# A change to a kernel

A Trainium2 kernel in raw Bass. Each change is traced through the code before it is run; then its result is given, and at the end why.

## The inputs

From the reference program:

~~~python
D_MODEL = 2048
BATCH = 1
SEQ = 512
DEPTH = 2
DEC_BATCH = 1
DEC_SEQ = 32
PAST_LEN = 256
CHUNK = 64
N_MIXERS = 2
N_HEADS = 16
HEAD_DIM = D_MODEL // N_HEADS
N_ATTN = (DEPTH + 1) // 2
N_HGRN = DEPTH // 2
Q_BLOCK = 128
SUB_CHUNK = 16
N_PROJ = 4
EPS = 1e-6
LB_FLOOR = 1e-30
kernel_name = 'stickbreak_hgrn2_streaming_step'
_drawn_inputs = setup_inputs
def setup_inputs(seed: int = 0) -> dict:
    key = jax.random.key(seed)
    ks = jax.random.split(key, 13)
    nrm = jax.random.normal
    scale = D_MODEL ** -0.5
    return {
        'x_prompt': nrm(ks[0], (BATCH, SEQ, D_MODEL), jnp.float32),
        'x_sample': nrm(ks[1], (DEC_BATCH, DEC_SEQ, D_MODEL), jnp.float32),
        'cache_k': nrm(ks[2], (N_ATTN, DEC_BATCH, PAST_LEN, N_HEADS, HEAD_DIM), jnp.float32),
        'cache_v': nrm(ks[3], (N_ATTN, DEC_BATCH, PAST_LEN, N_HEADS, HEAD_DIM), jnp.float32),
        'state_hgrn': 0.5 * nrm(ks[4], (N_HGRN, DEC_BATCH, N_HEADS, HEAD_DIM, HEAD_DIM), jnp.float32),
        'norm_w': 1.0 + 0.02 * nrm(ks[5], (DEPTH, D_MODEL), jnp.float32),
        'w_in': scale * nrm(ks[6], (DEPTH, D_MODEL, N_PROJ * D_MODEL), jnp.float32),
        'w_out': scale * nrm(ks[7], (DEPTH, D_MODEL, D_MODEL), jnp.float32),
        'q_norm_w': 1.0 + 0.02 * nrm(ks[8], (N_ATTN, HEAD_DIM), jnp.float32),
        'k_norm_w': 1.0 + 0.02 * nrm(ks[9], (N_ATTN, HEAD_DIM), jnp.float32),
        'hgrn_norm_w': 1.0 + 0.02 * nrm(ks[10], (N_HGRN, HEAD_DIM), jnp.float32),
        'hgrn_lb': 0.5 * nrm(ks[11], (N_HGRN, D_MODEL), jnp.float32),
    }
def setup_inputs(seed=0):
    import zlib
    import numpy as np
    out = dict(_drawn_inputs(seed))
    spreads = {}
    factors = {'state_hgrn': 3.916, 'q_norm_w': 22.056, 'hgrn_norm_w': 5.002}
    for name, (base, spread) in spreads.items():
        noise = np.random.default_rng([zlib.crc32(name.encode()), seed]).standard_normal(out[name].shape)
        drawn = base * np.exp(spread * noise) if base else spread * noise
        out[name] = __import__('jax').numpy.asarray(drawn.astype(out[name].dtype))
    for name, factor in factors.items():
        out[name] = (out[name] * factor).astype(out[name].dtype)
    return out
~~~

## The kernel

This version passes the check below. Parts that the changes do not touch are left out, as marked.

~~~python
from contextlib import ExitStack
import concourse.bass as bass
from concourse import mybir
F32 = mybir.dt.float32
F32R = mybir.dt.float32r
BF16 = mybir.dt.bfloat16
I32 = mybir.dt.int32
ALU = mybir.AluOpType
ACT = mybir.ActivationFunctionType
P = 128
D = 2048
KT = D // P
H = 16
SEQ, SAMPLE, PAST = 512, 32, 256
T = SEQ + SAMPLE
HT = T // 2
NB = SEQ // P
LAST = T - P
SROW = P - SAMPLE
EPS = 1e-6
MASKED = -1e30
LB_FLOOR = 1e-30
LB_TOP = 1.0 - 1e-6
TWO60 = float(2.0 ** 60)
LN_TWO60 = 41.58883083359672
KH = KT // 2
RING = 4
AHEAD = 3
HEAD_HALVES = 8
IN_HALVES = H * HEAD_HALVES
OUT_HALVES = KT * 2
LAYER_HALVES = IN_HALVES + OUT_HALVES
ALL_HALVES = 2 * LAYER_HALVES
LAYER_TILES = LAYER_HALVES // 2
Z_COL = [0, 512, 896, 1152]
Z_LEN = [512, 384, 256, 128]
Z_PAST0, Z_PAST1, Z_NEW = 1280, 1312, 1344
Z_ALL = 1376
LEVELS = [64, 32, 16, 8, 4, 2, 1]
MASK_COL = {m: 64 * i for i, m in enumerate(LEVELS)}
X_CHUNKS = [0, 2, 4, 8, 12, KT]
LAST_SPLIT = [{-1: range(0, 4), 0: [], 1: range(4, 12), 2: [], 3: [], 4: range(12, 15), 5: [], 6: []},
              {-1: range(0, 3), 0: range(3, 6), 1: range(6, 8), 2: range(8, 10), 3: range(10, 12), 4: range(12, 15),
               5: [], 6: []}]
LAST_FILL = [{-1: range(0, 4), 0: [], 1: [4, 5, 6], 2: [7, 8], 3: [9, 10], 4: [11, 12], 5: [13], 6: [14]},
             {-1: range(0, 3), 0: [3, 4], 1: [5, 6], 2: [7, 8], 3: [9], 4: [10, 11], 5: [12], 6: [13, 14]}]
class Chain:
    def __init__(self, eng, sem):
        self.eng, self.sem, self.base, self.n = eng, sem, 0, 0
    def done(self, ins):
        ins.then_inc(self.sem, 1)
        self.n += 1
        return self.n
    def wait(self, mark=None):
        self.eng.wait_ge(self.sem, self.base + (self.n if mark is None else mark))
    def enter(self, i, first, per):
        self.outer, self.first, self.per = self.base + self.n, first, per
        self.base, self.n = i * per + self.outer, 0
    def leave(self, times):
        assert self.n == self.per, (self.n, self.per)
        self.base, self.n = self.outer + self.per * times, 0
def encoder_step(nc, x_prompt, x_sample, cache_k, cache_v, state_hgrn, norm_w, w_in, w_out, q_norm_w, k_norm_w,
                 hgrn_norm_w, hgrn_lb, y_prompt, y_sample, k_prompt, v_prompt, s_prompt, k_sample, v_sample,
                 s_sample):
    x_residual = nc.dram_tensor("x_residual", (KT, P, T), F32, kind="Internal").ap()
    with ExitStack() as ctx:
        def sb(name, shape, dt=F32):
            return ctx.enter_context(nc.sbuf_tensor(name, shape, dt))
        def sem(name):
            return ctx.enter_context(nc.semaphore(name))
# ... lines 71 to 76 left out
        Y = sb("Y", [P, 4, T])
        rstd_x = sb("rstd_x", [P, T])
# ... lines 79 to 92 left out
        WORK = 10208
        work_at = -(-nc.sbuf_base // 32) * 32
        work = ctx.enter_context(nc.sbuf_tensor("work", [P, WORK], F32))
        def work_r(name, at, n):
            return nc.alloc_sbuf_tensor_at(name, [P, n], F32R, offset=work_at + 4 * at)[:]
        psum = ctx.enter_context(nc.psum_tensor("psum", [P, 8, 512], F32))
        acc = [psum[:, 0:2, 0:HT], psum[:, 2:4, 0:HT]]
        M = [psum[:, 4 + i, :] for i in range(4)]
        M01 = psum[:, 4:6, :]
        NORM = [vecs[:, 0:KT], vecs[:, KT:2 * KT]]
        LB_RAW = vecs[:, 32:48]
        WQ, WK, WO = vecs[:, 48:49], vecs[:, 49:50], vecs[:, 50:51]
        LB, ONE_LB, LOG_A, LOG_BA = small[:, 0], small[:, 1], small[:, 2], small[:, 3]
        LB_E, LB_T, LB_R, LB_Q = small[:, 4], small[:, 5], small[:, 6], small[:, 7]
        WQS = small[:, 7, 1:2]
        class Carve:
            def __init__(self):
                self.at = 0
            def __call__(self, n):
                v = work[:, self.at:self.at + n]
                self.at += n
                assert self.at <= WORK, self.at
                return v
# ... lines 116 to 142 left out
        A = c(SEQ + SAMPLE)
        v_nat_r = c(5 * P).rearrange("p (b d) -> p b d", b=5)
        kd_nat = c(5 * P).rearrange("p (b d) -> p b d", b=5)
        S = c(6 * P).rearrange("p (b d) -> p b d", b=6)
# ... lines 147 to 162 left out
        x_in = x_old + x_new + x_more
        XB = len(x_in)
# ... lines 165 to 168 left out
        consts_ready = sem("consts_ready"); pool_chain = sem("pool_chain")
# ... lines 170 to 172 left out
        evacuated = sem("evacuated")
        vecs_turned = sem("vecs_turned"); vecs_ready = sem("vecs_ready")
        x_turned = sem("x_turned"); x_copied = sem("x_copied"); x_scaled = sem("x_scaled")
        x_squared = sem("x_squared"); x_summed = sem("x_summed"); x_stored = [sem("x_stored0"), sem("x_stored1")]
        x_old_loaded = [sem("x_old_loaded0"), sem("x_old_loaded1")]
        rms_summed = sem("rms_summed"); rstd_ready = sem("rstd_ready")
        act_hi_ready = sem("act_hi_ready"); act_lo_ready = sem("act_lo_ready")
        full_ready = sem("full_ready")
        qk_squared = sem("qk_squared"); stage_a = sem("att_sums_and_turns"); qk_rstd = sem("qk_rstd")
        v_copied = sem("v_copied"); past_copied = sem("past_copied")
        qk_normed = sem("qk_normed"); stage_b = sem("att_scores"); k_copied = sem("k_copied")
        soft_log = sem("soft_log"); sp_ready = sem("sp_ready"); stage_c = sem("att_cumulated")
        k_last_copied = sem("k_last_copied"); weights_ready = sem("weights_ready"); stage_d = sem("att_mixed")
        gate_ls = sem("gate_ls"); gate_log = sem("gate_log"); gate_sig = sem("gate_sig"); gate_ready = sem("gate_ready")
        o_ready = sem("o_ready")
# ... lines 188 to 201 left out
        NL = len(LEVELS)
        def added(l, n):
            return n + (l * LAYER_TILES + 4 * H + 1)
        def stored_all(l, b):
            return 16 * len(range(b, KT, (XB, 2)[l]))
        block = ctx.enter_context(nc.Block())
        w_in_v = [w_in[l].rearrange("(kh kt p) c -> kh p kt c", p=P, kt=KH) for l in range(2)]
# ... lines 209 to 215 left out
        def _(sp_eng):
            xp = x_prompt[0].rearrange("(b p) c -> p b c", p=P)
            def half(g, slot, src):
                if not (isinstance(g, int) and g < RING):
                    sp_eng.wait_ge(lo_ready, g - RING + 1)
                sp_eng.dma_start(w_raw[:, slot], src).then_inc(raw_loaded[slot], 16)
            def in_half(l, h, u):
                half(h * HEAD_HALVES + (l * LAYER_HALVES + u), u % RING,
                     w_in_v[l][u % 2][:, :, bass.ds(h * P + (u // 2) * D, P)])
            def load_x(q):
                cols = slice(X_CHUNKS[q] * P, X_CHUNKS[q + 1] * P)
                sp_eng.dma_start(x_nat[:, :, cols], xp[:, :, cols]).then_inc(x_loaded[q], 16)
            sp_eng.dma_start(vec_rows[0:32, :], norm_w.rearrange("l (k p) -> (l k) p", p=P)).then_inc(vec_loaded, 16)
            sp_eng.dma_start(vec_rows[32:48, :], hgrn_lb.rearrange("l (k p) -> (l k) p", p=P)).then_inc(vec_loaded, 16)
            sp_eng.dma_start(vec_rows[48:49, :], q_norm_w).then_inc(vec_loaded, 16)
            sp_eng.dma_start(vec_rows[49:50, :], k_norm_w).then_inc(vec_loaded, 16)
            sp_eng.dma_start(vec_rows[50:51, :], hgrn_norm_w).then_inc(vec_loaded, 16)
            load_x(0)
            sp_eng.dma_start(x_nat_s, x_sample[0]).then_inc(x_s_loaded, 16)
            for u in range(2):
                in_half(0, 0, u)
                load_x(u + 1)
            load_x(3)
            load_x(4)
            for l in range(2):
                if l == 0:
                    sp_eng.wait_ge(x_copied, 10)
                for u in range(2 if l == 0 else 0, HEAD_HALVES):
                    in_half(l, 0, u)
                with sp_eng.Fori(1, H) as h:
                    for u in range(HEAD_HALVES):
                        in_half(l, h, u)
                out0 = l * LAYER_HALVES + IN_HALVES
                def out_pair(i, first, last):
                    for u in range(4):
                        half(i * 4 + (out0 + u), u, w_out_v[l][u // 2][:, :, bass.ds(i * (2 * P) + (u % 2) * P, P)])
                    for par in range(2):
                        if first:
                            if par == 0:
                                sp_eng.wait_ge(qk_normed if l == 0 else r_qk, H)
                            if par == 0:
                                for b, stored in enumerate((x_in_stored, x_stored)[l]):
                                    sp_eng.wait_ge(stored, stored_all(l, b))
                        else:
                            sp_eng.wait_ge(evacuated, added(l, i * 2 + (par - 2)))
                        sp_eng.dma_start(x_old[par], x_residual[bass.ds(i * 2 + par, 1)].rearrange("a p t -> (a p) t")
                                         ).then_inc(x_old_loaded[par], 16)
                out_pair(0, True, False)
                with sp_eng.Fori(1, KT // 2) as i:
                    out_pair(i, False, False)
            sp_eng.wait_ge(v_stored, 32 * H)
            sp_eng.wait_ge(k_stored, 32 * H)
            sp_eng.wait_ge(s_stored, 32 * H)
            for par in range(2):
                sp_eng.wait_ge(y_stored[par], 32 * (KT // 2))
                sp_eng.wait_ge(x_stored[par], 16 * (KT // 2))
        @block.gpsimd
        def _(pool):
# ... lines 274 to 311 left out
            def add_squares(n, squares):
                pool.wait_ge(x_squared, n + 1)
                if not (isinstance(n, int) and n == 0):
                    pool.wait_ge(x_summed, n)
                pool.tensor_tensor(sq_sum, sq_sum, squares, ALU.add).then_inc(x_summed, 1)
# ... lines 317 to 325 left out
        def _(pe):
            def turn(out, in_, n=P, **kw):
                return pe.matmul(out, in_, ident[0:n, 0:n], is_transpose=True, start=True, stop=True, **kw)
            def part(slot, par, ks, wait_act=None, opens=None):
                for k in ks:
                    if wait_act is not None:
                        pe.wait_ge(act_lo_ready, wait_act + k + 1)
                    for n, (w, a) in enumerate(((w_hi, act_hi), (w_hi, act_lo), (w_lo, act_hi))):
                        for j in range(2):
                            mm = pe.matmul(acc[par][:, j, :], w[:, slot, k % KH, :], a[:, k, j * HT:(j + 1) * HT],
                                           start=(k == 0 and n == 0), stop=(k == KT - 1 and n == 2))
                return mm
            def half_ready(g, t, kh):
                pe.wait_ge(lo_ready, g + 1)
                if kh == 0 and not (isinstance(t, int) and t < 2):
                    pe.wait_ge(evacuated, t - 1)
            def half(g, slot, t, par, kh, wait_act=None):
                half_ready(g, t, kh)
                part(slot, par, range(kh * KH, (kh + 1) * KH), wait_act).then_inc(half_done, 1)
            def in_half(l, h, u, wait_act=None):
                half(h * HEAD_HALVES + (l * LAYER_HALVES + u), u % RING, h * 4 + (l * LAYER_TILES + u // 2),
                     (u // 2) % 2, u % 2, wait_act)
# ... lines 348 to 420 left out
            def rec_turn_v(h):
                pe.wait_ge(evacuated, h * 4 + (LAYER_TILES + 3))
                if not (isinstance(h, int) and h == 0):
                    pe.wait_ge(r_ocp, h)
                for b in range(NB):
                    turn(M[3][:, b * P:(b + 1) * P], Y[:, 2, b * P:(b + 1) * P])
                turn(M[2][:, 0:P], Y[:, 2, LAST:T]).then_inc(r_vT, 1)
            def rec_level(h, i, bank):
                m = LEVELS[i]
                pe.wait_ge(r_x, h * NL + (i + 1))
                x = xl[i % 2]
                for b in range(NB):
                    rhs = x[:, b * P:(b + 1) * P].rearrange("p (b j) -> p b j", j=2 * m)[:, :, m:2 * m]
                    mm = pe.matmul(M[bank][:, b * 64:(b + 1) * 64], x[:, b * P:(b + 1) * P], rhs,
                                   start=True, stop=True)
                if m <= SAMPLE // 2:
                    rhs = x[:, SEQ:T].rearrange("p (b j) -> p b j", j=2 * m)[:, :, m:2 * m]
                    mm = pe.matmul(M[bank][:, 256:256 + SAMPLE // 2], x[:, LAST:T], rhs, start=True, stop=True)
                mm.then_inc(r_lev, 1)
# ... lines 440 to 493 left out
            def mixer_stage(l, h, u):
                if l == 0:
                    if u == 1:
                        att_scores(h)
                    elif u == 4:
                        att_cumulated(h)
                    elif u == 6:
                        att_mixed(h)
                else:
                    rec_stage(h, u)
            def first_stage(l, h):
                if l == 0:
                    att_sums_and_turns(h)
                else:
                    rec_turn_v(h)
            pe.wait_ge(ident_ready, 1)
            pe.wait_ge(vec_loaded, 16 * 5)
            turn(M[0][:, 0:51], vec_rows, n=51).then_inc(vecs_turned, 1)
            def start_turn(k):
                if k in X_CHUNKS:
                    pe.wait_ge(x_loaded[X_CHUNKS.index(k)], 16)
                if k == 1:
                    pe.wait_ge(vecs_ready, 1)
                if k >= 3:
                    pe.wait_ge(x_copied, k - 2)
                    pe.wait_ge(x_s_copied, k - 2)
                at = 2 + 2 * (k % 3)
                for b in range(NB):
                    turn(psum[:, at, b * P:(b + 1) * P], x_nat[:, b, k * P:(k + 1) * P])
                if k == 0:
                    pe.wait_ge(x_s_loaded, 16)
                turn(psum[:, at + 1, 0:SAMPLE], x_nat_s[:, k * P:(k + 1) * P], n=SAMPLE).then_inc(x_turned, 1)
            LAG = 3
            for k in range(KT + LAG):
                if k < KT:
                    start_turn(k)
                if k == LAG:
                    half_ready(0, 0, 0)
                if k == LAG + KH:
                    half_ready(1, 0, 1)
                if k >= LAG:
                    mm = part((k - LAG) // KH, 0, [k - LAG], 0)
                    if (k - LAG) % KH == KH - 1:
                        mm.then_inc(half_done, 1)
            def rms_sum(l):
                pe.wait_ge(x_summed, (l + 1) * KT)
                pe.matmul(M[0], ones, sq_sum[:, 0:SEQ], start=True, stop=True)
                pe.matmul(M[1][:, 0:SAMPLE], ones, sq_sum[:, SEQ:T], start=True, stop=True).then_inc(rms_summed, 1)
            for l in range(2):
                for u in range(HEAD_HALVES):
                    if l or u >= 2:
                        in_half(l, 0, u, 2 * l * KT if u < 2 else None)
                    if u == 2:
                        if l == 0:
                            pe.wait_ge(x_copied, KT)
                            pe.wait_ge(x_s_copied, KT)
                            pe.wait_ge(consts_ready, 1)
                        rms_sum(l)
                first_stage(l, 0)
                with pe.Fori(0, H - 1) as h:
                    for u in range(HEAD_HALVES):
                        in_half(l, h + 1, u)
                        mixer_stage(l, h, u)
                    first_stage(l, h + 1)
                g0, t0, w0 = l * LAYER_HALVES + IN_HALVES, l * LAYER_TILES + 4 * H, (2 * l + 1) * KT
                for u in range(-1, 7):
                    if u >= 0:
                        mixer_stage(l, H - 1, u)
                    for k in LAST_FILL[l][u]:
                        for par in range(2):
# ... lines 564 to 566 left out
                            if k == KH - 1:
                                mm.then_inc(half_done, 1)
                for par in range(2):
                    part(2 + par, par, [KT - 1], w0).then_inc(half_done, 1)
                def out_pair(l, i):
                    for u in range(4):
                        half(i * 4 + (l * LAYER_HALVES + IN_HALVES + u), u, i * 2 + (l * LAYER_TILES + 4 * H + u % 2),
                             u % 2, u // 2)
                        if l == 1 and u < 2:
                            turn_y(i * 2 + (u - 2), u)
                def turn_y(n, par):
                    pe.wait_ge(evacuated, added(1, n))
                    if not (isinstance(n, int) and n == 0):
                        pe.wait_ge(y_copied, n)
                    for b in range(NB):
                        turn(M[0][:, b * P:(b + 1) * P], x_new[par][:, b * P:(b + 1) * P])
                    turn(M[1][:, 0:P], x_new[par][:, LAST:T]).then_inc(y_turned, 1)
# ... lines 584 to 589 left out
        def _(act):
            ch = Chain(act, act_chain)
            nc.scalar.preload_act_table_set("natural_log_exp_and_others")
            def func(out, in_, f, **kw):
                return nc.scalar.activation(out, in_, f, **kw)
            def hi(g, slot):
                if not (isinstance(g, int) and g < RING):
                    act.wait_ge(half_done, g - RING + 1)
                act.wait_ge(raw_loaded[slot], raw_count(g, slot))
                func(w_hi[:, slot], w_raw[:, slot], ACT.Copy).then_inc(hi_ready, 1)
            def raw_count(g, slot):
                if isinstance(g, int):
                    return 16 * (g // RING + 1)
                return (g - slot) * 4 + 16
            def split_ahead(l, h, u):
                g = h * HEAD_HALVES + (l * LAYER_HALVES + u + AHEAD)
                hi(g, (u + AHEAD) % RING)
            def act_split(ks):
                for k in ks:
                    func(act_hi[:, k, :], full[:, k, :], ACT.Copy).then_inc(act_hi_ready, 1)
            def att_square(h):
                act.wait_ge(evacuated, h * 4 + 2)
                if not (isinstance(h, int) and h == 0):
                    act.wait_ge(qk_normed, h)
                func(qk_sq, Y[:, 0:2, :], ACT.Square).then_inc(qk_squared, 1)
                func(qk_hi, Y[:, 0:2, :], ACT.Square).then_inc(qk_hi_ready, 1)
            def att_load_past_k(h):
                act.dma_start(past_k, past_k_v[:, :, bass.ds(h, 1), :].rearrange("p b h d -> p b (h d)")).then_inc(past_k_loaded, 16)
            def att_load_past_v(h):
                act.dma_start(past_v, past_v_v[:, :, bass.ds(h, 1), :].rearrange("p b h d -> p b (h d)")).then_inc(past_v_loaded, 16)
# ... lines 620 to 675 left out
            def att_next(h, u):
                if u == 2:
                    act.wait_ge(stage_a, h)
                    att_load_past_k(h)
                elif u == 7:
                    act.wait_ge(stage_d, h)
                    att_square(h)
                    att_load_past_v(h)
            def rec_next(h, u):
                if u == 5:
                    act.wait_ge(evacuated, h * 4 + (LAYER_TILES + 2))
                    ch.done(func(r_tmp, Y[:, 0:2, :], ACT.Abs))
                    ch.wait()
                    ch.done(func(r_tmp, r_tmp, ACT.Exp, scale=-1.0))
                    ch.wait()
                    func(r_tmp, r_tmp, ACT.Ln, bias=one_c[:]).then_inc(r_log, 1)
                elif u == 6:
                    act.wait_ge(r_ls, h + 1)
                    ch.done(func(lse, r_tmp[:, 1], ACT.Abs, bias=LOG_BA[:, bass.ds(h, 1)]))
                    ch.wait()
                    ch.done(func(lse, lse, ACT.Exp, scale=-1.0))
                    ch.wait()
                    func(lse, lse, ACT.Ln, bias=one_c[:]).then_inc(r_lse, 1)
                    func(r_tmp[:, 0], r_tmp[:, 0], ACT.Exp).then_inc(r_sig, 1)
                    act.wait_ge(r_kx, h + 1)
                    func(kk, kk, ACT.Exp).then_inc(r_kexp, 1)
            def level_exp(h, i):
                n = T if LEVELS[i] <= SAMPLE // 2 else SEQ
                act.wait_ge(r_diff, h * NL + (i + 1))
                func(dl[i % 2][:, 0:n], dl[i % 2][:, 0:n], ACT.Exp).then_inc(r_dexp, 1)
# ... lines 706 to 740 left out
            def rec_decays(h):
                level_exp(h, 0)
                act.wait_ge(r_kdx, h + 1)
                func(kd, kd, ACT.Exp).then_inc(r_kde, 1)
                level_exp(h, 1)
                act.wait_ge(r_cum, h + 1)
                func(eb, cum, ACT.Exp).then_inc(r_eb, 1)
            def rec_norm(h):
                act.wait_ge(r_ssq, h + 1)
                act.wait_ge(r_olo, h + 1)
                ch.done(func(o_sq[:, 0:SEQ], M[0], ACT.Ln, scale=1.0 / P, bias=eps[:]))
                ch.done(func(o_sq[:, SEQ:T], M[1][:, 0:SAMPLE], ACT.Ln, scale=1.0 / P, bias=eps[:]))
                ch.wait()
                func(o_sq, o_sq, ACT.Exp, scale=-0.5).then_inc(r_orstd, 1)
            def load_state(h):
                act.dma_start(S[:, 0, :], state_hgrn[0, 0][bass.ds(h, 1)].rearrange("h a b -> (h a) b")).then_inc(s_loaded, 16)
            act.wait_ge(vecs_ready, 1)
            ch.done(func(LB_E, LB_T, ACT.Exp))
            for k in range(KT + 1):
                if k < KT:
                    act.wait_ge(x_turned, k + 1)
                    if k >= XB:
                        act.wait_ge(x_in_stored[k % XB], 16 * (k // XB))
                        act.wait_ge(x_scaled, k - XB + 1)
                        act.wait_ge(x_squared, k - XB + 1)
                    func(x_in[k % XB][:, 0:SEQ], psum[:, 2 + 2 * (k % 3), :], ACT.Copy).then_inc(x_copied, 1)
                if k:
                    act.wait_ge(x_scaled, k)
                    func(act_hi[:, k - 1, :], x_tmp[(k - 1) % 2], ACT.Copy).then_inc(act_hi_ready, 1)
                if k == 1:
                    hi(0, 0)
                if k == 7:
                    hi(1, 1)
                if k < KT:
                    act.wait_ge(x_copied, k + 1)
                    act.wait_ge(x_s_copied, k + 1)
                    act.dma_start(x_residual[k], x_in[k % XB]).then_inc(x_in_stored[k % XB], 16)
                    if k >= 2:
                        act.wait_ge(x_summed, k - 1)
                    func((x_sq, x_sq_b)[k % 2], x_in[k % XB], ACT.Square).then_inc(x_squared, 1)
            hi(2, 2)
            act.wait_ge(vecs_ready, 2)
            ch.done(func(LOG_A, LB_R, ACT.Ln))
            ch.done(func(LOG_BA, ONE_LB, ACT.Ln))
            act.wait_ge(consts_ready, 1)
            def rms(l):
                act.wait_ge(rms_summed, l + 1)
                for b, stored in enumerate((x_in_stored, x_stored)[l]):
                    act.wait_ge(stored, stored_all(l, b))
                if l:
                    act.wait_ge(evacuated, LAYER_TILES)
                ch.done(func(rstd_x[:, 0:SEQ], M[0], ACT.Ln, scale=1.0 / D, bias=eps[:]))
                ch.done(func(rstd_x[:, SEQ:T], M[1][:, 0:SAMPLE], ACT.Ln, scale=1.0 / D, bias=eps[:]))
                ch.wait()
                func(rstd_x[:], rstd_x[:], ACT.Exp, scale=-0.5).then_inc(rstd_ready, 1)
            for l in range(2):
                if l == 1:
                    act.wait_ge(full_ready, KT)
                    act_split(range(2, KT))
                for u in range(HEAD_HALVES):
                    split_ahead(l, 0, u)
                    if u == 2:
                        rms(l)
                        if l == 0:
                            att_load_past_k(0)
                            att_load_past_v(0)
                        else:
                            load_state(0)
                    if l == 0 and u == 7:
                        att_square(0)
                    elif l == 1 and u >= 5:
                        rec_next(0, u)
                if l == 1:
                    rec_decays(0)
                with act.Fori(0, H - 1) as h:
                    ch.enter(h, 0, 10 if l == 0 else 12)
# ... lines 817 to 831 left out
                for u in range(-1, 7):
                    if u == -1:
                        act.wait_ge(half_done, g0)
                        act.wait_ge(o_ready, l * H + H - 1)
                    else:
                        (att_act if l == 0 else rec_act)(H - 1, u)
                    act_split(LAST_SPLIT[l][u])
                    if u == 1:
                        hi(g0 + 3, 3)
                    if u == 4 - l:
                        hi(g0 + 4, 0)
                    if u == 5:
                        hi(g0 + 5, 1)
                if l == 1:
                    rec_norm(H - 1)
                act.wait_ge(o_ready, (l + 1) * H)
                act_split([KT - 1])
                def out_pair(l, i, first=False, last=False):
                    for u in range(4):
                        if not ((first and u < 3) or (last and l == 1 and u + AHEAD >= 4)):
                            hi(i * 4 + (l * LAYER_HALVES + IN_HALVES + u + AHEAD), (u + AHEAD) % RING)
                        if l == 0 and u >= 2:
                            out_tile(i, u - 2, last)
                        if l == 1 and u < 2 and not first:
                            put_y(i - 1, u)
                def out_tile(i, par, last):
                    n = i * 2 + par
                    if last and par:
                        act.wait_ge(half_done, LAYER_HALVES)
                        act.wait_ge(full_ready, 2)
                        act_split(range(0, 2))
                    act.wait_ge(evacuated, added(l, n))
                    func(full[:, bass.ds(n, 1), :].rearrange("p a t -> p (a t)"), x_new[par], ACT.Copy,
                         scale=NORM[1][:, bass.ds(n, 1)]).then_inc(full_ready, 1)
# ... lines 866 to 869 left out
                def put_y(i, par):
                    n = i * 2 + par
                    act.wait_ge(y_turned, n + 1)
                    if not (isinstance(i, int) and i == 0):
                        act.wait_ge(y_stored[par], i * 32)
                    ch.done(func(y_nat[par][:, 0:NB, :], M[0].rearrange("p (b d) -> p b d", b=NB), ACT.Copy))
                    func(y_nat[par][:, 4, :], M[1][:, 0:P], ACT.Copy).then_inc(y_copied, 1)
                    ch.wait()
                    act.wait_ge(y_copied, n + 1)
                    act.dma_start(y_prompt_v[:, :, bass.ds(n * P, P)], y_nat[par][:, 0:NB, :]).then_inc(y_stored[par], 16)
                    act.dma_start(y_sample[0][:, bass.ds(n * P, P)], y_nat[par][SROW:P, 4, :]).then_inc(y_stored[par], 16)
# ... lines 881 to 893 left out
        def _(dve):
            ch = Chain(dve, dve_chain)
            def lo(g, slot):
                dve.wait_ge(hi_ready, g + 1)
                dve.tensor_tensor(w_lo[:, slot], w_raw[:, slot], w_hi[:, slot].bitcast(F32), ALU.subtract
                                  ).then_inc(lo_ready, 1)
            def split_ahead(l, h, u):
                lo(h * HEAD_HALVES + (l * LAYER_HALVES + u + AHEAD), (u + AHEAD) % RING)
            def act_split(base, ks=range(KT)):
                for k in ks:
                    dve.wait_ge(act_hi_ready, base + k + 1)
                    dve.tensor_tensor(act_lo[:, k, :], full[:, k, :], act_hi[:, k, :].bitcast(F32), ALU.subtract
                                      ).then_inc(act_lo_ready, 1)
            def evacuate(l, h, j):
                dve.wait_ge(half_done, h * HEAD_HALVES + (l * LAYER_HALVES + 2 * j + 2))
                if l == 0 and j < 2 and not (isinstance(h, int) and h == 0):
                    dve.wait_ge(qk_normed, h)
                dve.tensor_tensor(Y[:, j, :].rearrange("p (a t) -> p a t", a=2), acc[j % 2],
                                  rstd_x[:].rearrange("p (a t) -> p a t", a=2), ALU.mult).then_inc(evacuated, 1)
            def att_dve(h, u):
                if u == 0:
                    dve.wait_ge(stage_a, h + 1)
                    if not (isinstance(h, int) and h == 0):
                        dve.wait_ge(v_stored, h * 32)
                    ch.done(dve.tensor_copy(v_nat[:, 0:NB, :], M[3].rearrange("p (b d) -> p b d", b=NB)))
                    dve.wait_ge(past_copied, h + 1)
                    dve.tensor_copy(v_nat[:, 4, :], M[2][:, 64:192]).then_inc(v_copied, 1)
                    dve.wait_ge(qk_rstd, h + 1)
                    ch.done(dve.scalar_tensor_tensor(out=qn, in0=Y[:, 0, :], scalar=WQS, in1=qk_sq[:, 0, :],
                                                     op0=ALU.mult, op1=ALU.mult))
                    dve.scalar_tensor_tensor(out=kn, in0=Y[:, 1, :], scalar=WK, in1=qk_sq[:, 1, :],
                                             op0=ALU.mult, op1=ALU.mult).then_inc(qk_normed, 1)
                elif u == 1:
                    dve.wait_ge(qkn_hi_ready, h + 1)
                    dve.wait_ge(qk_normed, h + 1)
# ... lines 929 to 932 left out
                elif u == 2:
                    dve.wait_ge(gate_sig, h + 1)
                    dve.tensor_tensor(gate, Y[:, 3, :], g_tmp, ALU.mult).then_inc(gate_ready, 1)
                    dve.wait_ge(v_hi_ready, h + 1)
                    dve.wait_ge(v_copied, h + 1)
                    dve.tensor_tensor(v_lo, v_nat[:, 0:3, :], v_hi.bitcast(F32), ALU.subtract).then_inc(v_lo_ready, 1)
                elif u == 3:
                    dve.wait_ge(soft_log, h + 1)
                    for k, (at, src) in enumerate(((0, M[0]), (512, M[1][:, 0:384]), (896, M[2][:, 0:480]))):
                        n = src.shape[-1]
                        ins = dve.scalar_tensor_tensor(out=za[:, at:at + n], in0=src, scalar=0.0,
                                                       in1=za[:, at:at + n], op0=ALU.max, op1=ALU.add)
                        ins.then_inc(soft, 1) if k == 2 else ch.done(ins)
                elif u == 4:
                    dve.wait_ge(sp_hi_ready, h + 1)
# ... lines 948 to 959 left out
            def att_next(h, u):
                if u == 7:
                    dve.wait_ge(qk_hi_ready, h + 1)
                    dve.tensor_tensor(qk_lo, qk_sq, qk_hi.bitcast(F32), ALU.subtract).then_inc(qk_lo_ready, 1)
            def rec_log_sigmoids(h):
                dve.wait_ge(r_log, h + 1)
                dve.scalar_tensor_tensor(out=r_tmp, in0=Y[:, 0:2, :], scalar=0.0, in1=r_tmp,
                                         op0=ALU.min, op1=ALU.subtract).then_inc(r_ls, 1)
            def rec_next(h, u):
                if u == 6:
                    if not (isinstance(h, int) and h == 0):
                        dve.wait_ge(r_lev, h * NL)
                    dve.wait_ge(r_ls, h + 1)
                    dve.tensor_tensor(kk, r_tmp[:, 1], Y[:, 1, :], ALU.subtract).then_inc(r_kx, 1)
                    dve.wait_ge(r_lse, h + 1)
                    ch.done(dve.tensor_scalar(cum, r_tmp[:, 1], LOG_BA[:, bass.ds(h, 1)], 0.0, ALU.add, ALU.max))
                    ch.wait()
                    ch.done(dve.tensor_tensor(cum, cum, lse, ALU.add))
                    ch.wait()
                    ch.done(dve.tensor_scalar(lse, cum, LOG_A[:, bass.ds(h, 1)], 0.0, ALU.add, ALU.min))
                    dve.wait_ge(r_sig, h + 1)
                    ch.done(dve.tensor_tensor(qs, Y[:, 0, :], r_tmp[:, 0], ALU.mult))
                    ch.wait()
                    dve.tensor_tensor_scan(cum, run_on[:], lse, 0.0, ALU.mult, ALU.add).then_inc(r_cum, 1)
                elif u == 7:
                    dve.wait_ge(r_kexp, h + 1)
                    dve.tensor_scalar(kk, kk, ONE_LB[:, bass.ds(h, 1)], None, ALU.mult).then_inc(r_qk, 1)
# ... lines 987 to 989 left out
                def cut(v):
                    v = v[:, 0:n].rearrange("p (b j) -> p b j", j=2 * m)
                    return v[:, :, 0:m], v[:, :, m:2 * m]
# ... lines 993 to 1026 left out
            def rec_distances(h):
                dve.wait_ge(r_cum, h + 1)
                level(h, 0, 0)
                for b in range(5):
                    n = P if b < NB else SAMPLE
                    v = cum[:, b * P:b * P + n]
                    ins = dve.tensor_tensor(kd[:, b * P:b * P + n], v[:, n - 1:n].broadcast_to([P, n]), v, ALU.subtract)
                    ins.then_inc(r_kdx, 1) if b == NB else ch.done(ins)
                level(h, 1, 0)
            def rec_dve(h, u):
# ... lines 1037 to 1082 left out
                elif u == 4:
# ... lines 1084 to 1088 left out
                    dve.wait_ge(r_gsig, h + 1)
                    dve.tensor_tensor(gate_r, Y[:, 3, :], g_tmp_r, ALU.mult).then_inc(r_gate, 1)
                elif u == 5:
                    put(h, 5, 0)
# ... lines 1093 to 1097 left out
            def rec_gate(h):
                dve.wait_ge(r_orstd, h + 1)
                dve.wait_ge(r_gate, h + 1)
                ch.done(dve.scalar_tensor_tensor(out=o_cp, in0=o_cp, scalar=WO, in1=o_sq, op0=ALU.mult, op1=ALU.mult))
                ch.wait()
                dve.tensor_tensor(full[:, bass.ds(h, 1), :].rearrange("p a t -> p (a t)"), o_cp, gate_r, ALU.mult
                                  ).then_inc(o_ready, 1)
# ... lines 1105 to 1109 left out
            for k in range(KT + 1):
                if k < KT:
                    dve.wait_ge(x_turned, k + 1)
                    if k >= XB:
                        dve.wait_ge(x_in_stored[k % XB], 16 * (k // XB))
                        dve.wait_ge(x_scaled, k - XB + 1)
                        dve.wait_ge(x_squared, k - XB + 1)
                    dve.tensor_copy(x_in[k % XB][:, SEQ:T], psum[:, 3 + 2 * (k % 3), 0:SAMPLE]).then_inc(x_s_copied, 1)
                    if k >= 2:
                        dve.wait_ge(act_lo_ready, k - 1)
                    dve.wait_ge(x_s_copied, k + 1)
                    dve.wait_ge(x_copied, k + 1)
                    dve.tensor_scalar(x_tmp[k % 2], x_in[k % XB], NORM[0][:, k:k + 1], None, ALU.mult
                                      ).then_inc(x_scaled, 1)
                if k:
                    dve.wait_ge(act_hi_ready, k)
                    dve.wait_ge(x_scaled, k)
                    dve.tensor_tensor(act_lo[:, k - 1, :], x_tmp[(k - 1) % 2], act_hi[:, k - 1, :].bitcast(F32),
                                      ALU.subtract).then_inc(act_lo_ready, 1)
                if k == 1:
                    lo(0, 0)
                if k == 7:
                    lo(1, 1)
            lo(2, 2)
            dve.wait_ge(act_chain, 1)
            ch.done(dve.reciprocal(LB_R, LB_E))
            ch.wait()
            ch.done(dve.tensor_tensor(LB_T, LB_E, LB_R, ALU.mult))
            ch.wait()
            ch.done(dve.tensor_tensor(LB, LB_T, LB_T, ALU.subtract))
# ... lines 1140 to 1143 left out
            ch.wait()
            dve.tensor_scalar(LB_R, LB, LB_FLOOR, TWO60, ALU.max, ALU.mult).then_inc(vecs_ready, 1)
            dve.wait_ge(act_chain, 3)
            ch.done(dve.tensor_scalar(LOG_A, LOG_A, -LN_TWO60, None, ALU.add))
            ch.wait()
            ch.done(dve.tensor_tensor(LOG_BA, LOG_BA, LOG_A, ALU.subtract))
            for l in range(2):
                if l == 1:
                    act_split(2 * KT)
                for u in range(HEAD_HALVES):
                    split_ahead(l, 0, u)
                    if u == 2:
                        dve.wait_ge(rstd_ready, l + 1)
                    if u in (2, 4, 6):
                        evacuate(l, 0, u // 2 - 1)
                    if l == 1 and u == 6:
                        rec_log_sigmoids(0)
                    (att_next if l == 0 else rec_next)(0, u)
                if l == 1:
                    rec_distances(0)
# ... lines 1164 to 1185 left out
                for u in range(-1, 8):
                    if u >= 0:
                        (att_dve if l == 0 else rec_dve)(H - 1, u)
                    if u < 7:
                        act_split((2 * l + 1) * KT, LAST_SPLIT[l][u])
                    if u == 1:
                        lo(g0 + 3, 3)
                    if u == 4 - l:
                        lo(g0 + 4, 0)
                    if u == 5:
                        lo(g0 + 5, 1)
                if l == 1:
                    rec_gate(H - 1)
                act_split((2 * l + 1) * KT, [KT - 1])
                def out_pair(l, i, first=False, last=False):
                    for par in range(2):
                        for u in ((0, 1, 2), (3,))[par]:
                            if (first and u < 3) or (last and l == 1 and u + AHEAD >= 4):
                                continue
                            lo(i * 4 + (l * LAYER_HALVES + IN_HALVES + u + AHEAD), (u + AHEAD) % RING)
                        dve.wait_ge(half_done, i * 4 + (l * LAYER_HALVES + IN_HALVES + par + 3))
                        dve.wait_ge(x_old_loaded[par], i * 16 + (16 * (KT // 2) * l + 16))
                        if not (isinstance(i, int) and i == 0):
# ... lines 1209 to 1214 left out
                        dve.tensor_tensor(x_new[par].rearrange("p (a t) -> p a t", a=2), acc[par],
                                          x_old[par].rearrange("p (a t) -> p a t", a=2), ALU.add).then_inc(evacuated, 1)
                out_pair(l, 0, first=True)
                with dve.Fori(1, KT // 2 - 1) as i:
                    out_pair(l, i)
                out_pair(l, KT // 2 - 1, last=True)
_INS = ["x_prompt", "x_sample", "cache_k", "cache_v", "state_hgrn", "norm_w", "w_in", "w_out", "q_norm_w",
        "k_norm_w", "hgrn_norm_w", "hgrn_lb"]
_OUTS = [(1, SEQ, D), (1, SAMPLE, D), (1, 1, SEQ, H, P), (1, 1, SEQ, H, P), (1, 1, H, P, P),
         (1, 1, SAMPLE, H, P), (1, 1, SAMPLE, H, P), (1, 1, H, P, P)]
def kernel(**inputs):
# ... lines 1226 to 1230 left out
    for name in _INS:
        a = _np.ascontiguousarray(inputs[name])
        arrays[f"in_{name}"] = a
        args.append(nc.dram_tensor(f"in_{name}", a.shape, F32, kind="ExternalInput").ap())
    for i, shape in enumerate(_OUTS):
        args.append(nc.dram_tensor(f"out_{i}", shape, F32, kind="ExternalOutput").ap())
# ... lines 1237 to 1240 left out
~~~

## The check

Each version is built for the chip and then run in the instruction-level simulator with its race detector on. The run must end, and the outputs must be finite and agree with the reference within bounds. A version can fail by a data race, a semaphore race, a deadlock, NaN or inf, wrong values, a read of memory that it has not written, or a refusal by the build. The simulator fills memory that was never written with NaN and refuses most reads of bytes that still belong to an earlier tile.

## Change 1, to the kernel above

~~~diff
--- before.py
+++ after.py
@@ -38,6 +38,7 @@
 Z_ALL = 1376
 LEVELS = [64, 32, 16, 8, 4, 2, 1]
 MASK_COL = {m: 64 * i for i, m in enumerate(LEVELS)}
+START_SPLITS = [1, 2, 8, 10, 14, 16]
 X_CHUNKS = [0, 2, 4, 8, 12, KT]
 LAST_SPLIT = [{-1: range(0, 4), 0: [], 1: range(4, 12), 2: [], 3: [], 4: range(12, 15), 5: [], 6: []},
               {-1: range(0, 3), 0: range(3, 6), 1: range(6, 8), 2: range(8, 10), 3: range(10, 12), 4: range(12, 15),
@@ -178,7 +179,7 @@
         rms_summed = sem("rms_summed"); rstd_ready = sem("rstd_ready")
         act_hi_ready = sem("act_hi_ready"); act_lo_ready = sem("act_lo_ready")
         full_ready = sem("full_ready")
-        qk_squared = sem("qk_squared"); stage_a = sem("att_sums_and_turns"); qk_rstd = sem("qk_rstd")
+        first_scaled = sem("first_scaled"); qk_squared = sem("qk_squared"); stage_a = sem("att_sums_and_turns"); qk_rstd = sem("qk_rstd")
         v_copied = sem("v_copied"); past_copied = sem("past_copied")
         qk_normed = sem("qk_normed"); stage_b = sem("att_scores"); k_copied = sem("k_copied")
         soft_log = sem("soft_log"); sp_ready = sem("sp_ready"); stage_c = sem("att_cumulated")
@@ -222,6 +223,8 @@
             def in_half(l, h, u):
                 half(h * HEAD_HALVES + (l * LAYER_HALVES + u), u % RING,
                      w_in_v[l][u % 2][:, :, bass.ds(h * P + (u // 2) * D, P)])
+            def first_half(u):
+                half(u, u, w_in_v[0][u // 2][:, :, (u % 2) * D:(u % 2) * D + P])
             def load_x(q):
                 cols = slice(X_CHUNKS[q] * P, X_CHUNKS[q + 1] * P)
                 sp_eng.dma_start(x_nat[:, :, cols], xp[:, :, cols]).then_inc(x_loaded[q], 16)
@@ -233,14 +236,17 @@
             load_x(0)
             sp_eng.dma_start(x_nat_s, x_sample[0]).then_inc(x_s_loaded, 16)
             for u in range(2):
-                in_half(0, 0, u)
+                first_half(u)
                 load_x(u + 1)
+            sp_eng.wait_ge(x_copied, 1)
             load_x(3)
+            sp_eng.wait_ge(x_copied, 3)
+            first_half(2)
             load_x(4)
+            sp_eng.wait_ge(x_copied, 5)
+            first_half(3)
             for l in range(2):
-                if l == 0:
-                    sp_eng.wait_ge(x_copied, 10)
-                for u in range(2 if l == 0 else 0, HEAD_HALVES):
+                for u in range(4 if l == 0 else 0, HEAD_HALVES):
                     in_half(l, 0, u)
                 with sp_eng.Fori(1, H) as h:
                     for u in range(HEAD_HALVES):
@@ -527,28 +533,28 @@
             for k in range(KT + LAG):
                 if k < KT:
                     start_turn(k)
-                if k == LAG:
-                    half_ready(0, 0, 0)
-                if k == LAG + KH:
-                    half_ready(1, 0, 1)
                 if k >= LAG:
-                    mm = part((k - LAG) // KH, 0, [k - LAG], 0)
-                    if (k - LAG) % KH == KH - 1:
-                        mm.then_inc(half_done, 1)
+                    f = k - LAG
+                    for par in range(2):
+                        if f % KH == 0:
+                            half_ready(par + 2 * (f // KH), par, f // KH)
+                        mm = part(par + 2 * (f // KH), par, [f], 0)
+                        if f % KH == KH - 1:
+                            mm.then_inc(half_done, 1)
             def rms_sum(l):
                 pe.wait_ge(x_summed, (l + 1) * KT)
                 pe.matmul(M[0], ones, sq_sum[:, 0:SEQ], start=True, stop=True)
                 pe.matmul(M[1][:, 0:SAMPLE], ones, sq_sum[:, SEQ:T], start=True, stop=True).then_inc(rms_summed, 1)
             for l in range(2):
-                for u in range(HEAD_HALVES):
-                    if l or u >= 2:
-                        in_half(l, 0, u, 2 * l * KT if u < 2 else None)
+                if l == 0:
+                    pe.wait_ge(x_copied, KT)
+                    pe.wait_ge(x_s_copied, KT)
+                    pe.wait_ge(consts_ready, 1)
+                    rms_sum(0)
+                for u in range(0 if l else 4, HEAD_HALVES):
+                    in_half(l, 0, u, 2 * KT if u < 2 else None)
                     if u == 2:
-                        if l == 0:
-                            pe.wait_ge(x_copied, KT)
-                            pe.wait_ge(x_s_copied, KT)
-                            pe.wait_ge(consts_ready, 1)
-                        rms_sum(l)
+                        rms_sum(1)
                 first_stage(l, 0)
                 with pe.Fori(0, H - 1) as h:
                     for u in range(HEAD_HALVES):
@@ -767,10 +773,9 @@
                 if k:
                     act.wait_ge(x_scaled, k)
                     func(act_hi[:, k - 1, :], x_tmp[(k - 1) % 2], ACT.Copy).then_inc(act_hi_ready, 1)
-                if k == 1:
-                    hi(0, 0)
-                if k == 7:
-                    hi(1, 1)
+                if k in START_SPLITS:
+                    g = START_SPLITS.index(k)
+                    hi(g, g % RING)
                 if k < KT:
                     act.wait_ge(x_copied, k + 1)
                     act.wait_ge(x_s_copied, k + 1)
@@ -778,7 +783,7 @@
                     if k >= 2:
                         act.wait_ge(x_summed, k - 1)
                     func((x_sq, x_sq_b)[k % 2], x_in[k % XB], ACT.Square).then_inc(x_squared, 1)
-            hi(2, 2)
+            hi(6, 2)
             act.wait_ge(vecs_ready, 2)
             ch.done(func(LOG_A, LB_R, ACT.Ln))
             ch.done(func(LOG_BA, ONE_LB, ACT.Ln))
@@ -797,16 +802,17 @@
                 if l == 1:
                     act.wait_ge(full_ready, KT)
                     act_split(range(2, KT))
-                for u in range(HEAD_HALVES):
+                if l == 0:
+                    rms(0)
+                    att_load_past_k(0)
+                    att_load_past_v(0)
+                for u in range(0 if l else 4, HEAD_HALVES):
                     split_ahead(l, 0, u)
                     if u == 2:
-                        rms(l)
-                        if l == 0:
-                            att_load_past_k(0)
-                            att_load_past_v(0)
-                        else:
-                            load_state(0)
+                        rms(1)
+                        load_state(0)
                     if l == 0 and u == 7:
+                        act.wait_ge(first_scaled, 1)
                         att_square(0)
                     elif l == 1 and u >= 5:
                         rec_next(0, u)
@@ -840,7 +846,7 @@
                         hi(g0 + 3, 3)
                     if u == 4 - l:
                         hi(g0 + 4, 0)
-                    if u == 5:
+                    if u == 6 - l:
                         hi(g0 + 5, 1)
                 if l == 1:
                     rec_norm(H - 1)
@@ -919,6 +925,7 @@
                     dve.wait_ge(past_copied, h + 1)
                     dve.tensor_copy(v_nat[:, 4, :], M[2][:, 64:192]).then_inc(v_copied, 1)
                     dve.wait_ge(qk_rstd, h + 1)
+                    dve.wait_ge(first_scaled, 1)
                     ch.done(dve.scalar_tensor_tensor(out=qn, in0=Y[:, 0, :], scalar=WQS, in1=qk_sq[:, 0, :],
                                                      op0=ALU.mult, op1=ALU.mult))
                     dve.scalar_tensor_tensor(out=kn, in0=Y[:, 1, :], scalar=WK, in1=qk_sq[:, 1, :],
@@ -1126,11 +1133,13 @@
                     dve.wait_ge(x_scaled, k)
                     dve.tensor_tensor(act_lo[:, k - 1, :], x_tmp[(k - 1) % 2], act_hi[:, k - 1, :].bitcast(F32),
                                       ALU.subtract).then_inc(act_lo_ready, 1)
-                if k == 1:
-                    lo(0, 0)
-                if k == 7:
-                    lo(1, 1)
-            lo(2, 2)
+                if k in START_SPLITS:
+                    g = START_SPLITS.index(k)
+                    lo(g, g % RING)
+            for j in range(2):
+                dve.wait_ge(half_done, 3 + j)
+                dve.tensor_copy(Y[:, j, :].rearrange("p (a t) -> p a t", a=2), acc[j]).then_inc(evacuated, 1)
+            lo(6, 2)
             dve.wait_ge(act_chain, 1)
             ch.done(dve.reciprocal(LB_R, LB_E))
             ch.wait()
@@ -1150,11 +1159,16 @@
             for l in range(2):
                 if l == 1:
                     act_split(2 * KT)
-                for u in range(HEAD_HALVES):
+                if l == 0:
+                    dve.wait_ge(rstd_ready, 1)
+                    dve.wait_ge(evacuated, 2)
+                    dve.tensor_tensor(Y[:, 0:2, :], Y[:, 0:2, :], rstd_x[:].unsqueeze(1).broadcast_to([P, 2, T]),
+                                      ALU.mult).then_inc(first_scaled, 1)
+                for u in range(0 if l else 4, HEAD_HALVES):
                     split_ahead(l, 0, u)
                     if u == 2:
-                        dve.wait_ge(rstd_ready, l + 1)
-                    if u in (2, 4, 6):
+                        dve.wait_ge(rstd_ready, 2)
+                    if u == 6 or (l == 1 and u in (2, 4)):
                         evacuate(l, 0, u // 2 - 1)
                     if l == 1 and u == 6:
                         rec_log_sigmoids(0)
@@ -1192,7 +1206,7 @@
                         lo(g0 + 3, 3)
                     if u == 4 - l:
                         lo(g0 + 4, 0)
-                    if u == 5:
+                    if u == 6 - l:
                         lo(g0 + 5, 1)
                 if l == 1:
                     rec_gate(H - 1)
~~~

### Trace

1. The hunks, in order.
 - `START_SPLITS = [1, 2, 8, 10, 14, 16]`: a new list of the loop trips at which weight halves 0 to 5 are split.
 - `first_scaled`: a new semaphore.
 - SP: `first_half(u)` loads w_in halves 0 to 3 in a new order (slots 0 to 3, `raw_loaded[0..3]`). New `x_copied` waits at 1, 3, 5 replace the wait at 10. The layer 0 loop starts at u=4.
 - PE: the start loop runs `part` for par 0 and par 1, so it touches `acc[0]` and `acc[1]`. `rms_sum(0)` moves ahead of u=4.
 - ACT: `hi` is called at the `START_SPLITS` trips, then `hi(6, 2)`. `rms(0)` and the past loads move. `first_scaled` is waited before `att_square(0)`. `hi(g0 + 5, 1)` moves to u == 6 - l.
 - DVE: `lo` follows the same pattern. Two raw copies of `acc[j]` go to Y[:, 0:2], `evacuated` is incremented twice, and a later in-place multiply by `rstd_x` increments `first_scaled`. There is a wait on it in `att_dve`, and `lo(g0 + 5, 1)` moves.

2. Does the new load order match the slots that PE reads? `half(u, u, w_in_v[0][u // 2][:, :, (u % 2) * D:(u % 2) * D + P])` puts kh = u // 2 and projection u % 2 into slot u. PE uses `part(par + 2 * (f // KH), par, [f], 0)`.
 - f=0: slots 0 and 1, kh 0, projections 0 and 1.
 - f=8: slots 2 and 3, kh 1.
 The weight index is `k % KH`, 0 at f=8. The mapping agrees.

3. Can SP, ACT, DVE and PE block one another in the start loop?
 - SP waits for `x_copied` 1 before `load_x(3)`, having already issued x chunks 0 to 2, which cover k=0 to 7. `x_copied` 3 and 5 need only k=0 to 4. These waits are met.
 - PE at k=3 needs `lo_ready` 2. `lo(0)` is at DVE trip 1 and `lo(1)` at trip 2; trip 2 needs `x_turned` 3, which PE gives at k=2.
 - PE at k=11 (f=8) needs `lo_ready` 3 and 4, from DVE trips 8 and 10. Trip 10 needs `x_turned` 11, given at PE k=10 before f=7.
 - ACT trip 14 calls `hi(4, 0)`, which waits `half_done` 1. That comes from f=7, PE k=10, needing `act_lo_ready` 8. Trip 16 calls `hi(5, 1)` and needs `half_done` 2, from the same PE trip.
 - `hi(6, 2)` needs `half_done` 3, from f=15 at PE k=18, which needs `act_lo_ready` 16. DVE posts that in trip 16 before its `lo(5)`.
 No cycle appears here.

4. Which PSUM banks does the start loop now use? `acc = [psum[:, 0:2, 0:HT], psum[:, 2:4, 0:HT]]`, so par 0 is banks 0 and 1, and par 1 is banks 2 and 3. The turns use `at = 2 + 2 * (k % 3)`:
 - k=0, 3, 6, 9, 12, 15: banks 2 and 3.
 - k=1, 4, and so on: banks 4 and 5.
 - k=2, 5, and so on: banks 6 and 7.
 No hunk touches `start_turn`, ACT's `psum[:, 2 + 2 * (k % 3), :]` or DVE's `psum[:, 3 + 2 * (k % 3), 0:SAMPLE]`. Before the change only `acc[0]` was filled in this loop, outside banks 2 to 7. Now `acc[1]` and every third turn share banks 2 and 3.

5. Does anything order the shared accesses? PE trip k=3:
 - `start_turn(3)` waits `x_copied` 1 and `x_s_copied` 1, writes bank 2 columns 0 to 511 and bank 3 columns 0 to 31, and raises `x_turned` to 4.
 - f=0, par 0: `half_ready(0, 0, 0)` and `act_lo_ready` 1, then 6 matmuls into banks 0 and 1.
 - f=0, par 1: `half_ready(1, 1, 0)` waits `lo_ready` 2. As t = 1, it skips the `evacuated` wait. `act_lo_ready` 1 is already met. Then 6 matmuls write columns 0 to 271 of banks 2 and 3, the first with start.
 
 ACT trip 3 waits `x_turned` 4, then copies bank 2 into `x_in[3 % XB]` and increments `x_copied` to 4. DVE trip 3 waits the same mark and copies bank 3 columns 0 to 31.

 Would `lo_ready` 2 or `act_lo_ready` 1 imply that those copies are done? `lo(1)` sits in DVE trip 2, ahead of DVE's trip 3 copy. `hi(1)` sits in ACT trip 2, ahead of ACT's trip 3 copy. Neither mark orders the matmul after the reads. PE next waits on `x_copied` in `start_turn(4)`, for 2, which does not cover k=3 either. The PE write of `acc[1]` and the ACT and DVE reads of turn 3 are unordered and overlap in bytes.

6. Does a schedule exist that makes it harmless? The Trainium skill's PSUM page says two engines on one bank and quadrant at once raise a collision, and that the hardware does not stall for it. The missing wait leaves that open at k=3, then again at k=6, 9, 12 and 15, where f=3, 6, 9 and 12 write the same banks right after the turn.

 Even if the copies always won, `start_turn(6)` writes bank 2 columns 0 to 511 with start, over the partial sums of f=0 to 2. The rest of `acc[1]` would add onto turned x or lose its earlier terms. Thus the K projection of head 0 is wrong on every schedule as well. The same overwriting recurs up to k=15.

7. The remaining places, briefly.
 - `evacuated` reaches 2 after the DVE copies wait `half_done` 3 and 4. PE's in_half(0, 0, 4) has t=2 and waits `evacuated` 1, so `acc[0]` is free by then.
 - The raw Y copies are read by the in-place multiply only after `dve.wait_ge(evacuated, 2)` and `rstd_ready` 1, and `att_square(0)` waits `first_scaled` 1. `rstd_x` broadcast over two rows lies in SBUF, as does Y, which suits VectorE.
 - `rms_sum(0)` writes banks 4 and 5 after `x_copied` 16 and `x_s_copied` 16, so those turns have been read.
 - Halves 0 to 5 come from `START_SPLITS`, 6 is explicit, and `split_ahead` at u=4 gives 7. The sequence has no gap.
 - `hi(g0 + 5, 1)` and `lo(g0 + 5, 1)` move together: u=6 for layer 0, u=5 for layer 1. att_act, att_dve and their stages are partly left out; nothing above rests on them.

8. Weighing. The waits allow progress, so a deadlock is not expected. The first fault met is at trip 3: `part(1, 1, [0], 0)` writes banks 2 and 3 while ACT and DVE may still read turn 3 from the same columns, with no wait between them. The overwritten partial sums would give wrong values too, but only later. The race detector is therefore forecast to stop the run first, on a PSUM data race.

Verdict before the run: it fails with a data race (chance of passing: 3 in 100).

### Result

The version failed with a data race.

~~~text
PsumBankConflict: PSUM bank conflict (core 0): PE WRITE(psum) and the earlier Activation READ(psum) both use PSUM bank 2, partitions 0-31, and nothing orders them: the earlier instruction is Activation instruction #15 and engine PE is only synchronized with Activation instructions through #12.
Prior Instruction I-3701 : ACT Activation wait:S[x_turned]>=4 out=[dt.float32@work_set+1632:[[10208, 128], [1, 512]]] in=[dt.float32@psum_set+1024:[[4096, 128], [1, 512]], 0, 1, 0] func=ActivationFunctionType.Copy  update:S[x_copied]++1
Current Instruction I-576 :  PE Matmult wait:S[act_lo_ready]>=1 out=[dt.float32@psum_set+1024:[[4096, 128], [1, 272]]] in=[dt.float32r@act_hi_set:[[8704, 128], [1, 272]], dt.float32r@w_hi_set+1024:[[4096, 128], [1, 128]]] start_tensor_calc=True stop_tensor_calc=False tile_size=(128, 128) tile_position=(0, 0) 
~~~

## Trying a fix

Steps 4 to 6 found this fault. PE's I-576 is f=0, par 1: it writes `acc[1]` in bank 2 after `act_lo_ready` 1, while Activation instruction #15 copies turn 3 (`x_turned` 4). Turns need banks outside both accumulators, hence the two pairs 4/5 and 6/7.

~~~diff
--- before.py
+++ after.py
@@ -521,8 +521,8 @@
                 if k == 1:
                     pe.wait_ge(vecs_ready, 1)
-                if k >= 3:
-                    pe.wait_ge(x_copied, k - 2)
-                    pe.wait_ge(x_s_copied, k - 2)
-                at = 2 + 2 * (k % 3)
+                if k >= 2:
+                    pe.wait_ge(x_copied, k - 1)
+                    pe.wait_ge(x_s_copied, k - 1)
+                at = 6 - 2 * (k % 2)
                 for b in range(NB):
                     turn(psum[:, at, b * P:(b + 1) * P], x_nat[:, b, k * P:(k + 1) * P])
@@ -770,5 +770,5 @@
                         act.wait_ge(x_scaled, k - XB + 1)
                         act.wait_ge(x_squared, k - XB + 1)
-                    func(x_in[k % XB][:, 0:SEQ], psum[:, 2 + 2 * (k % 3), :], ACT.Copy).then_inc(x_copied, 1)
+                    func(x_in[k % XB][:, 0:SEQ], psum[:, 6 - 2 * (k % 2), :], ACT.Copy).then_inc(x_copied, 1)
                 if k:
                     act.wait_ge(x_scaled, k)
@@ -1122,5 +1122,5 @@
                         dve.wait_ge(x_scaled, k - XB + 1)
                         dve.wait_ge(x_squared, k - XB + 1)
-                    dve.tensor_copy(x_in[k % XB][:, SEQ:T], psum[:, 3 + 2 * (k % 3), 0:SAMPLE]).then_inc(x_s_copied, 1)
+                    dve.tensor_copy(x_in[k % XB][:, SEQ:T], psum[:, 7 - 2 * (k % 2), 0:SAMPLE]).then_inc(x_s_copied, 1)
                     if k >= 2:
                         dve.wait_ge(act_lo_ready, k - 1)
~~~

Turns leave banks 2 and 3 to `acc[1]`. Turn k waits for both copies of turn k-2, and k=1 still takes bank 4 behind `vecs_ready`. The tighter waits need only ACT and DVE trip k-2, whose needs PE has met: `hi(4, 0)` waits at trip 14, after the last turn's requirement. Left-out aliases of Y, which the raw copies now write before the `rstd_ready` wait, remain the main risk; passing is likely. Chance of passing: 84 in 100.

The patched version passed the check.

The run confirms that turns in banks 4 to 7 leave both accumulators alone, and that the tighter `x_copied` and `x_s_copied` waits do not deadlock; on a chip the patched version was not run. The patch cures the fault. It gives up the third turn buffer, so turn k waits for the copies of turn k-2 instead of k-3. The forecast's risk about Y guessed at left-out lines, and the run reports no conflict there.

## Why change 1 failed

What protected these lines before the change: only `acc[0]` was filled in the start loop. `acc[1]` came after it, behind `lo_ready` 3. The `hi(2, 2)` and `lo(2, 2)` behind that mark followed all turn copies of ACT and DVE.

The deciding rule is the check's: two engines on one PSUM bank and one group of 32 partitions need an order. The Trainium skill's PSUM page says a real overlap raises an error and mostly spoils the data read, so a chip is at risk wherever the two accesses meet in time.

The trace in hindsight. The verdict was right, and steps 4 and 5 decided it; both hold on the banks, the waits and the missing order. One detail of step 5 is false: by `start=(k == 0 and n == 0)` two of the six matmuls carry start, one in each bank, and not only the first. The conflict does not depend on it. The patched version settles the doubts of steps 3 and 7 for the simulator: the new SP waits, the split order and the in-place multiply by `rstd_x` all stand in it. Step 6's second fault, turn 6 over the sums of f=0 to 2, was never reached, since the conflict came first. The patched version lacks it, because no turn uses banks 2 or 3. Nothing decisive rested on left-out lines.

To carry over. When a change lets an accumulator start earlier, list the PSUM banks that other work in that loop rotates through, and check that the waits ahead of the matmul, its own or earlier ones on its engine, order it after their last readers, and that no later trip writes over the open sums.
